# A change to a kernel

A Trainium2 kernel in Tile. Each change is traced through the code before it is run; then its result is given, and at the end why.

## The inputs

From the reference program:

~~~python
D_MODEL = 1024
BATCH = 1
SEQ = 256
DEPTH = 2
D_MIX = D_MODEL
D_LRU = 3 * D_MODEL // 8
D_RET = 3 * D_MODEL // 8
D_SSM = D_MIX - D_LRU - D_RET
LRU_HEADS = 6
LRU_BLOCK = D_LRU // LRU_HEADS
CONV_WIDTH = 4
LRU_C = 8.0
RET_HEADS = 6
RET_HEAD_DIM = D_RET // RET_HEADS
RET_CHUNK = 128
ROPE_BASE = 10000.0
SSM_GROUP = 16
SSM_GROUPS = D_SSM // SSM_GROUP
SSM_STATE = 64
D_FF = ((8 * D_MODEL // 3 + 255) // 256) * 256
N_IN = 2 * D_LRU + 4 * D_RET + D_SSM
SPLITS = (D_LRU, 2 * D_LRU, 2 * D_LRU + D_RET, 2 * D_LRU + 2 * D_RET,
          2 * D_LRU + 3 * D_RET, 2 * D_LRU + 4 * D_RET)
N_MOD = 9
DEEPNORM_ALPHA = (2.0 * DEPTH) ** 0.25
DEEPNORM_BETA = (8.0 * DEPTH) ** -0.25
MACARON_HALF = 0.5
LN_EPS = 1e-5
kernel_name = "hymba_style_lru_retention_s5_macaron_deepnorm"
F32 = jnp.float32
~~~

The reference program's inputs, by name, type and shape:

~~~text
x: float32 [1, 256, 1024]
c: float32 [1, 1024]
positions: int32 [1, 256]
ada_w: float32 [2, 1024, 9216]
ada_b: float32 [2, 9216]
ln_g: float32 [2, 3, 1024]
ln_b: float32 [2, 3, 1024]
ffn1_w1: float32 [2, 1024, 2816]
ffn1_w3: float32 [2, 1024, 2816]
ffn1_w2: float32 [2, 2816, 1024]
mix_w_in: float32 [2, 1024, 2560]
conv_w: float32 [2, 4, 384]
conv_b: float32 [2, 384]
lru_wa: float32 [2, 6, 64, 64]
lru_ba: float32 [2, 384]
lru_wx: float32 [2, 6, 64, 64]
lru_bx: float32 [2, 384]
lru_lam: float32 [2, 384]
ret_gn_g: float32 [2, 384]
ret_gn_b: float32 [2, 384]
ssm_lam_re: float32 [2, 16, 64]
ssm_lam_im: float32 [2, 16, 64]
ssm_log_step: float32 [2, 16]
ssm_b_re: float32 [2, 16, 64, 16]
ssm_b_im: float32 [2, 16, 64, 16]
ssm_c_re: float32 [2, 16, 16, 64]
ssm_c_im: float32 [2, 16, 16, 64]
ssm_d: float32 [2, 256]
ssm_w_glu: float32 [2, 256, 256]
ssm_b_glu: float32 [2, 256]
mix_w_out: float32 [2, 1024, 1024]
ffn2_w1: float32 [2, 1024, 2816]
ffn2_w3: float32 [2, 1024, 2816]
ffn2_w2: float32 [2, 2816, 1024]
~~~

## The kernel

This version passes the check below. Parts that the changes do not touch are left out, as marked.

~~~python
import math
from contextlib import ExitStack
import concourse.bass as bass
import concourse.tile as tile
from concourse import mybir
from concourse._compat import with_exitstack
F32 = mybir.dt.float32
F32R = mybir.dt.float32r
I32 = mybir.dt.int32
AF = mybir.ActivationFunctionType
ALU = mybir.AluOpType
PSUM = bass.MemoryType.PSUM
L, D, T, FF = 2, 1024, 256, 2816
KD = D // 128
H, DH, CH = 6, 64, 128
ALPHA = (2.0 * L) ** 0.25
EPS = 1e-5
MAGIC = 1.5 * 2.0 ** 23
TWO_PI = 2.0 * math.pi
PI_IN = 3.1415925
C_ID, C_MASK, C_QD, C_KD, C_INV, C_END = 0, 128, 896, 1280, 1286, 1318
R_LNG, R_LNB, R_CW, R_CB, R_BA, R_BX, R_LAM = 0, 24, 48, 60, 63, 66, 69
R_SD, R_BG, R_LR, R_LI, R_LS, R_C = 72, 74, 76, 84, 96, 104
def _cw_parts():
    import numpy as np
    parts, rest = [], TWO_PI
    for _ in range(3):
        m, e = math.frexp(rest)
        p = math.floor(m * 2 ** 11) / 2 ** 11 * 2.0 ** e
        parts.append(p)
        rest -= p
    parts.append(float(np.float32(rest)))
    return parts
CW = _cw_parts()
# ... lines 35 to 50 left out
FFN_SLOTS = 21
HB = 4
RB = 3
@with_exitstack
def trunk_kernel(ctx: ExitStack, tc: tile.TileContext, a: dict, cst: bass.AP, out: bass.AP):
    nc = tc.nc
    V, S, G, PE, SP = nc.vector, nc.scalar, nc.gpsimd, nc.tensor, nc.sync
    cp = ctx.enter_context(tc.tile_pool(name="cp", bufs=1))
    wp = ctx.enter_context(tc.tile_pool(name="wp", bufs=HB))
    s4 = ctx.enter_context(tc.tile_pool(name="s4", bufs=13))
    s2 = ctx.enter_context(tc.tile_pool(name="s2", bufs=12))
    sm = ctx.enter_context(tc.tile_pool(name="sm", bufs=8))
    pr = ctx.enter_context(tc.tile_pool(name="pr", bufs=4, space=PSUM))
    py = ctx.enter_context(tc.tile_pool(name="py", bufs=2, space=PSUM))
    dp = ctx.enter_context(tc.tile_pool(name="dp", bufs=1, space=bass.MemoryType.DRAM))
    def t4(shape, name, dt=F32):
        return s4.tile(shape, dt, tag="s4", name=name)
    def t2(shape, name, dt=F32):
        return s2.tile(shape, dt, tag="s2", name=name)
    def small(shape, name):
        return sm.tile(shape, F32, tag="sm", name=name)
    def tiny(shape, name):
        return sm.tile(shape, F32, tag="ti", name=name, bufs=10)
    def bank(name):
        return pr.tile([128, 512], F32, tag="r", name=name)
    def acc2(name):
        return py.tile([128, 1024], F32, tag="y", name=name)
    cs = cp.tile([128, C_END], F32, name="cs")
    ident = cs[:, C_ID:C_ID + 128]
    cond = cp.tile([128, KD], F32, name="cond")
    hpi = cp.tile([128, 1], F32, name="hpi")
    mhalf = cp.tile([128, 6], F32, name="mhalf")
    PT = cp.tile([128, L, 128], F32, name="PT")
    abT = cp.tile([128, L, 72], F32, name="abT")
    x_res = cp.tile([128, 2, D], F32, name="x_res")
    xTh = cp.tile([128, 2, KD, 128], F32R, name="xTh")
    xTl = cp.tile([128, 2, KD, 128], F32R, name="xTl")
    modFM = cp.tile([128, L, 12, KD], F32, name="modFM")
    SB = cp.tile([128, L, 3, 2, KD], F32, name="SB")
    rc = cp.tile([128, 2, 32], F32, name="rc")
    rs = cp.tile([128, 2, 2, 32], F32, name="rs")
    sp8 = cp.tile([128, 2, L, 3], F32, name="sp8")
    ssmq = cp.tile([128, L, 8, 3], F32, name="ssmq")
    cs8 = cp.tile([128, 2, L, 8, 8], F32, name="cs8")
    gates = cp.tile([128, 2, 3, 128], F32, name="gates")
    glu = cp.tile([128, 2, 256], F32, name="glu")
    gn = cp.tile([128, 2, 384], F32, name="gn")
    BT = cp.tile([128, 2, 2, 128], F32, name="BT")
    CT = cp.tile([128, 3, 8, 2, 16], F32, name="CT")
    gtd = {}
    def fm(l, row, n):
        return PT[:, l, row:row + n]
    def reduce_2pi(x, shape, nm, stages=2):
        k, kp = small(shape, nm + "k"), small(shape, nm + "p")
        for st in range(stages):
            u = 4096.0 if (stages == 2 and st == 0) else 1.0
            G.tensor_scalar(k, x, 1.0 / (TWO_PI * u), MAGIC, op0=ALU.mult, op1=ALU.add)
            G.tensor_scalar(k, k, MAGIC, None, op0=ALU.subtract)
            for p in CW:
                G.tensor_scalar(kp, k, -p * u, None, op0=ALU.mult)
                G.tensor_tensor(x, x, kp, op=ALU.add)
        G.tensor_scalar(x, x, PI_IN, -PI_IN, op0=ALU.min, op1=ALU.max)
    def cosine(dst, tmp, x):
        S.activation(tmp, x, AF.Abs)
        S.activation(dst, tmp, AF.Sin, bias=hpi, scale=-1.0)
    class Piece:
        def __init__(self, shape, src, nm, lo_eng):
            self.raw = wp.tile([128, 2048], F32, tag="raw", name=nm, bufs=RB)
            self.shape, self.nm, self.lo_eng = shape, nm, lo_eng
            n = shape[0] * shape[1]
            SP.dma_start(self.raw[:, :n].rearrange("p (k f) -> p k f", k=shape[0]), src)
        def convert(self):
            n = self.shape[0] * self.shape[1]
            hi = wp.tile([128, 2048], F32R, tag="wh", name=self.nm + "h")
            lo = wp.tile([128, 2048], F32R, tag="wl", name=self.nm + "l")
            S.copy(hi[:, :n], self.raw[:, :n])
            self.lo_eng.tensor_tensor(lo[:, :n], self.raw[:, :n], hi[:, :n].bitcast(F32), op=ALU.subtract)
            self.hi = hi[:, :n].rearrange("p (k f) -> p k f", k=self.shape[0])
            self.lo = lo[:, :n].rearrange("p (k f) -> p k f", k=self.shape[0])
    descs = []
    def add_desc(shape, src, nm, eng=None):
        descs.append((shape, src, nm, eng or V))
    def rows_k(w, r0, r1, c0, c1):
        return w[r0:r1, c0:c1].rearrange("(k p) f -> p k f", p=128)
    def ffn_descs(l, s):
        w1, w3, w2 = [a[f"ffn{1 if s == 0 else 2}_{n}"][l] for n in ("w1", "w3", "w2")]
        for c in range(5):
            for w, nm in ((w1, "w1"), (w3, "w3")):
                if l == s == 0 and (c == 0 or (c == 1 and nm == "w1")):
                    continue
                for h in range(2):
# ... lines 142 to 147 left out
        for w, nm in ((w1, "w1"), (w3, "w3")):
# ... lines 149 to 152 left out
    OUT_ORDER = [(0, 1), (6, 7), (2, 3), (4, 5)]
    def mixer_descs(l):
        win, wout = a["mix_w_in"][l], a["mix_w_out"][l]
        def cols(c0, nm, eng=None):
            add_desc([8, 256], rows_k(win, 0, D, c0, c0 + 256), f"{nm}{l}", eng)
# ... lines 158 to 170 left out
    st = {"next": 0, "live": 0}
    ready = []
    def load_next():
        ready.append(Piece(*descs[st["next"]]))
        st["next"] += 1
        st["live"] += 1
        return ready[-1]
    def pump():
        while st["live"] < HB and st["next"] < len(descs):
            load_next().convert()
    def take():
        if not ready:
            pump()
        return ready.pop(0)
    def release(n=1):
        st["live"] -= n
    evq, postq, finq, bgq, adaq, lateq = [], [], [], [], [], []
    rate = [0.0, 0.0]
    def run(q):
        items, q[:] = list(q), []
        for f in items:
            f()
    def set_bg(items, slots, wait=0):
        bgq.extend(items)
        rate[0] = len(bgq) / slots
        rate[1] = -wait * rate[0]
    def slot():
        run(evq)
        pump()
        rate[1] += rate[0]
        run(lateq)
        run(adaq)
        while rate[1] >= 1.0 and bgq:
            bgq.pop(0)()
            rate[1] -= 1.0
    def flush_bg():
        while bgq:
            bgq.pop(0)()
            run(adaq)
        run(adaq)
        run(lateq)
    def mm3(o, lh, ll, rh, rl, start, stop):
        PE.matmul(o, lh, rh, start=start, stop=False)
        PE.matmul(o, lh, rl, start=False, stop=False)
        PE.matmul(o, ll, rh, start=False, stop=stop)
    def add_cond(acc, raw, kk, first, on_v):
        ck = cond[:, kk:kk + 1]
        if first:
            S.activation(acc, raw, AF.Identity, scale=ck)
        elif on_v:
            V.scalar_tensor_tensor(out=acc, in0=raw, scalar=ck, in1=acc, op0=ALU.mult, op1=ALU.add)
        else:
            S.activation(raw, raw, AF.Identity, scale=ck)
            G.tensor_tensor(acc, acc, raw, op=ALU.add)
    def ada_vec(l, j, ring=False):
        box = {}
        def item(q):
            if ring:
                rr = wp.tile([128, 2048], F32, tag="raw", name=f"adar{l}_{j}_{q}", bufs=RB)
# ... lines 230 to 254 left out
        def join():
            G.tensor_tensor(box["a"], box["a"], box["g"], op=ALU.add)
            finq.append(fin)
        def fin():
            aa = box["a"]
            for h in range(2):
                ps = bank(f"adas{l}_{j}{h}")
                for k in range(4):
                    kk = 4 * h + k
                    PE.transpose(ps[:, k * 128:(k + 1) * 128], aa[:, kk * 128:(kk + 1) * 128], ident)
                V.tensor_reduce(modFM[:, l, j, 4 * h:4 * h + 4], ps.rearrange("p (k t) -> p k t", k=4),
                                axis=mybir.AxisListType.X, op=ALU.add)
            V.tensor_tensor(modFM[:, l, j, :], modFM[:, l, j, :], abT[:, l, 8 * j:8 * j + 8], op=ALU.add)
            if j % 3 == 2:
                finq.append(gate_row)
        def gate_row():
            pt = bank(f"gtt{l}_{j}")
            PE.transpose(pt[0:32, 0:128], modFM[:, l, j:j + 4, :].rearrange("p j k -> p (j k)"), ident)
            row = small([32, 128], f"gtr{l}_{j}")
            S.mul(row, pt[0:32, 0:128], 1.0 if j == 5 else 0.5)
            gtd[l, j // 3] = dp.tile([D], F32, name=f"gtd{l}_{j}")
            SP.dma_start(gtd[l, j // 3].rearrange("(k p) -> k p", p=128), row[0:8, :])
        return [lambda q=q: item(q) for q in range(4)]
    def ln_of(l, s):
        return (l, s - 1) if s else ((l - 1, 2) if l else None)
    def make_SB(l, s):
        sh, sc = modFM[:, l, 3 * s, :], modFM[:, l, 3 * s + 1, :]
        So, Bo = SB[:, l, s, 0, :], SB[:, l, s, 1, :]
        V.tensor_scalar(So, sc, 1.0, None, op0=ALU.add)
        prev = ln_of(l, s)
        if prev is None:
            V.tensor_copy(Bo, sh)
        else:
            pl, ps = prev
            V.tensor_tensor(Bo, So, fm(pl, R_LNB + 8 * ps, 8), op=ALU.mult)
            V.tensor_tensor(Bo, Bo, sh, op=ALU.add)
            V.tensor_tensor(So, So, fm(pl, R_LNG + 8 * ps, 8), op=ALU.mult)
# ... lines 292 to 307 left out
    def split_half(t, h, m):
        V.tensor_tensor(xTl[:, t, 4 * h:4 * h + 4, :], m, xTh[:, t, 4 * h:4 * h + 4, :].bitcast(F32), op=ALU.subtract)
    def to_features(l, s, t):
        pss = []
        for h in range(2):
            ps = bank(f"xt{l}{s}{t}{h}")
            for k in range(4):
                kk = 4 * h + k
                PE.transpose(ps[:, k * 128:(k + 1) * 128], x_res[:, t, kk * 128:(kk + 1) * 128], ident)
            pss.append(ps)
        ms = [scale_half(l, s, t, h, pss[h], (V, S)[h]) for h in range(2)]
        for h in range(2):
            split_half(t, h, ms[h])
    def bcast_row(src, nm):
        b = t4([128, D], nm)
        SP.dma_start(b, src.rearrange("(o f) -> o f", o=1).to_broadcast([128, D]))
        return b
    class End:
        def __init__(self, l, s, nxt):
            self.l, self.s, self.nxt = l, s, nxt
            self.gt = bcast_row(gtd[l, s], f"gt{l}{s}")
            self.g = bcast_row(a["ln_g"][l, s], f"lng{l}{s}")
            self.b = bcast_row(a["ln_b"][l, s], f"lnb{l}{s}")
        def norm(self, t, y):
            l, s = self.l, self.s
            xr = x_res[:, t, :]
            tm = t4([128, D], f"tm{l}{s}{t}")
            st_ = tiny([128, 2, 6], f"st{l}{s}{t}")
            V.tensor_tensor(tm, y, self.gt, op=ALU.mult)
            V.scalar_tensor_tensor(out=xr, in0=xr, scalar=ALPHA, in1=tm, op0=ALU.mult, op1=ALU.add)
            for h in range(2):
                V.bn_stats(st_[:, h, :], xr[:, h * 512:(h + 1) * 512])
            mv = tiny([128, 2], f"mv{l}{s}{t}")
            V.bn_aggr(mv, st_)
            rstd = tiny([128, 1], f"rstd{l}{s}{t}")
            V.tensor_scalar(mv[:, 1:2], mv[:, 1:2], EPS, None, op0=ALU.add)
            G.tensor_tensor(rstd, mv[:, 1:2], mhalf[:, 0:1], op=ALU.pow)
            nm = tiny([128, 1], f"nm{l}{s}{t}")
            V.scalar_tensor_tensor(out=nm, in0=mv[:, 0:1], scalar=-1.0, in1=rstd, op0=ALU.mult, op1=ALU.mult)
            V.tensor_scalar(xr[:, 0:512], xr[:, 0:512], mv[:, 0:1], rstd, op0=ALU.subtract, op1=ALU.mult)
            S.activation(xr[:, 512:1024], xr[:, 512:1024], AF.Identity, bias=nm, scale=rstd)
            if self.nxt is None:
                for h in range(2):
                    hs = slice(h * 512, (h + 1) * 512)
                    V.tensor_tensor(xr[:, hs], xr[:, hs], self.g[:, hs], op=ALU.mult)
                    V.tensor_tensor(xr[:, hs], xr[:, hs], self.b[:, hs], op=ALU.add)
                    SP.dma_start(out[0, t * 128:(t + 1) * 128, hs], xr[:, hs])
        def features(self, t):
            if self.nxt is None:
                return
            to_features(*self.nxt, t)
            xr = x_res[:, t, :]
            G.tensor_tensor(xr, xr, self.g, op=ALU.mult)
            G.tensor_tensor(xr, xr, self.b, op=ALU.add)
    def ffn(l, s, nxt, xT1, late, begin=None):
        widths = [512] * 5 + [256]
        y = []
        h1, h3, hb, sl, gT = {}, {}, {}, {}, {}
        def up(ps, t, p, ks, n):
            for k in ks:
                kk = k % p.hi.shape[1]
                mm3(ps[:, :n], xTh[:, t, k, :], xTl[:, t, k, :], p.hi[:, kk, :], p.lo[:, kk, :], k == 0, k == KD - 1)
        def silu(c, t):
            n = widths[c]
            sl[t] = t2([128, 512], f"sl{l}{s}{c}{t}")
            S.activation(sl[t][:, :n], h1[t][:, :n], AF.Silu)
        def gate(c, t):
            n = widths[c]
            g = sl[t]
            V.tensor_tensor(g[:, :n], h3[t][:, :n], g[:, :n], op=ALU.mult)
            postq.append(lambda: trans(c, t, g))
        def trans(c, t, g):
            n = widths[c]
            ps = bank(f"gp{l}{s}{c}{t}")
            for k in range(n // 128):
                PE.transpose(ps[:, k * 128:(k + 1) * 128], g[:, k * 128:(k + 1) * 128], ident)
            def evac():
                gh = t2([128, 512], f"gh{l}{s}{c}{t}", F32R)
                gl = t2([128, 512], f"gl{l}{s}{c}{t}", F32R)
                S.copy(gh[:, :n], ps[:, :n])
                V.tensor_tensor(gl[:, :n], ps[:, :n], gh[:, :n].bitcast(F32), op=ALU.subtract)
                gT[c, t] = (gh, gl)
            evq.append(evac)
        def down(c, t, p, i):
            gh, gl = gT[c, t]
            for kk in range(2):
                k = 2 * i + kk
                ks = slice(k * 128, (k + 1) * 128)
                for h in range(2):
                    hs = slice(h * 512, (h + 1) * 512)
                    mm3(y[t][:, hs], gh[:, ks], gl[:, ks], p.hi[:, kk, hs], p.lo[:, kk, hs],
                        c == 0 and k == 0, c == 5 and k == 1)
# ... lines 400 to 469 left out
        for t in range(2):
            if t:
                slot()
            h1[t] = bank(f"h1{l}{s}5{t}")
            up(h1[t], t, p[0], range(8), 256)
            h3[t] = bank(f"h3{l}{s}5{t}")
            up(h3[t], t, p[1], range(8), 256)
            run(postq)
            evq.append(lambda t=t: (silu(5, t), gate(5, t)))
            if t:
                release(2)
        slot()
        q = [take() for _ in range(2)]
        down(4, 0, q[0], 0)
        run(postq)
        run(evq)
        down(4, 0, q[1], 1)
# ... lines 487 to 499 left out
        release()
        end.norm(1, y[1])
        return lambda: end.features(1)
    def rotary_tables():
        posi = sm.tile([128, 2, 1], I32, tag="posi", name="posi", bufs=1)
        SP.dma_start(posi, a["positions"].rearrange("b (t p o) -> p (b t) o", p=128, o=1))
        posf = tiny([128, 2], "posf")
        ang, ca = small([128, 2, 32], "ang"), small([128, 2, 32], "ca")
        def angles():
            V.tensor_copy(posf, posi[:, :, 0])
            for t in range(2):
                V.tensor_scalar(ang[:, t, :], cs[:, C_INV:C_END], posf[:, t:t + 1], None, op0=ALU.mult)
            reduce_2pi(ang, [128, 2, 32], "ang")
            lateq.append(sines)
        def sines():
            cosine(rc, ca, ang)
            S.activation(rs[:, :, 1, :], ang, AF.Sin)
            S.mul(rs[:, :, 0, :], rs[:, :, 1, :], -1.0)
        lateq.append(angles)
    def lru_params():
        lam = PT[:, :, R_LAM:R_LAM + 3]
        nl, e, z, z2, p = [tiny([128, L, 3], f"lp{i}") for i in range(5)]
        G.tensor_scalar(nl, lam, -1.0, None, op0=ALU.mult)
        def exps():
            S.activation(e, lam, AF.Abs)
            S.activation(e, e, AF.Exp, scale=-1.0)
            lateq.append(series)
        def series():
            V.tensor_scalar(z, e, 2.0, None, op0=ALU.add)
            V.reciprocal(z, z)
            G.tensor_tensor(z, z, e, op=ALU.mult)
            G.tensor_tensor(z2, z, z, op=ALU.mult)
            G.tensor_scalar(p, z2, 1.0 / 17.0, None, op0=ALU.mult)
            for n in (15, 13, 11, 9, 7, 5, 3):
                G.tensor_scalar(p, p, 1.0 / n, None, op0=ALU.add)
                G.tensor_tensor(p, p, z2, op=ALU.mult)
            G.tensor_scalar(p, p, 1.0, 2.0, op0=ALU.add, op1=ALU.mult)
            G.tensor_tensor(p, p, z, op=ALU.mult)
            G.tensor_scalar(nl, nl, 0.0, None, op0=ALU.max)
            G.tensor_tensor(nl, nl, p, op=ALU.add)
            G.tensor_scalar(sp8[:, 0], nl, 8.0, None, op0=ALU.mult)
            G.tensor_scalar(sp8[:, 1], nl, -8.0, None, op0=ALU.mult)
        lateq.append(exps)
    def ssm_steps():
        lr, li = PT[:, :, R_LR:R_LR + 8], PT[:, :, R_LI:R_LI + 8]
        sh = [128, L, 8]
        mag, er, ei = ssmq[:, :, :, 0], ssmq[:, :, :, 1], ssmq[:, :, :, 2]
        box = {}
        def angles():
            dt, x, thv = tiny(sh, "sdt"), tiny(sh, "sx"), small(sh, "sth")
            S.activation(dt, PT[:, :, R_LS:R_LS + 8], AF.Exp)
            G.tensor_tensor(x, lr, dt, op=ALU.mult)
            G.tensor_tensor(thv, li, dt, op=ALU.mult)
            reduce_2pi(thv, sh, "sth")
            an, cav = small([128, L, 8, 8], "san"), small([128, L * 64], "sca")
            for n in range(8):
                G.tensor_scalar(an[:, :, :, n], thv, float(2 ** n), None, op0=ALU.mult)
            av = an.rearrange("p l j n -> p (l j n)")
            reduce_2pi(av, [128, L * 64], "san", stages=1)
            def sines():
                cosine(cs8[:, 0].rearrange("p l j n -> p (l j n)"), cav, av)
                S.activation(cs8[:, 1].rearrange("p l j n -> p (l j n)"), av, AF.Sin)
                S.activation(mag, x, AF.Exp)
                lateq.append(steps)
            lateq.append(lambda: lateq.append(sines))
        def steps():
            zr, zi, den, d2 = [tiny(sh, f"sz{i}") for i in range(4)]
            V.tensor_tensor(den, lr, lr, op=ALU.mult)
            V.tensor_tensor(d2, li, li, op=ALU.mult)
            V.tensor_tensor(den, den, d2, op=ALU.add)
            V.reciprocal(den, den)
            G.tensor_tensor(zr, mag, cs8[:, 0, :, :, 0], op=ALU.mult)
            G.tensor_tensor(zi, mag, cs8[:, 1, :, :, 0], op=ALU.mult)
            G.tensor_scalar(zr, zr, 1.0, None, op0=ALU.subtract)
            G.tensor_tensor(er, zr, lr, op=ALU.mult)
            G.tensor_tensor(d2, zi, li, op=ALU.mult)
            G.tensor_tensor(er, er, d2, op=ALU.add)
            G.tensor_tensor(er, er, den, op=ALU.mult)
            G.tensor_tensor(ei, zi, lr, op=ALU.mult)
            G.tensor_tensor(d2, zr, li, op=ALU.mult)
            G.tensor_tensor(ei, ei, d2, op=ALU.subtract)
            G.tensor_tensor(ei, ei, den, op=ALU.mult)
        angles()
    class MixParams:
        pass
    def mix_params(l, P):
        box = {}
        def load():
            for w, nm in enumerate(("lru_wa", "lru_wx")):
                for par in range(2):
                    SP.dma_start(gates[par * 64:par * 64 + 64, w, :, par * 64:par * 64 + 64],
                                 a[nm][l].rearrange("(j g) i o -> i j g o", g=2)[:, :, par, :])
            SP.dma_start(glu, a["ssm_w_glu"][l].rearrange("(k p) f -> p k f", p=128))
            for i, nm in enumerate(("ret_gn_g", "ret_gn_b")):
                SP.dma_start(gn[:, i, :], a[nm][l].rearrange("(o f) -> o f", o=1).to_broadcast([128, 384]))
            ld = t4([128, 3, 256], f"ldp{l}")
            wk = t4([128, 4, 256], f"wkp{l}")
            box["b"] = ld[:, 0, :].rearrange("p (i j h) -> p i j h", i=2, h=16)
            for i, nm in enumerate(("ssm_b_re", "ssm_b_im")):
                SP.dma_start(box["b"][:, i], a[nm][l].rearrange("(j g) s h -> (g s) j h", g=2))
            box["c"] = []
            for i, nm in enumerate(("ssm_c_re", "ssm_c_im")):
                cn = ld[:, 1 + i, :].rearrange("p (u d s) -> p u d s", u=2, d=2)
                src = a[nm][l].rearrange("(u g) h s -> (g h) u s", u=2)
                for d in range(2):
                    SP.dma_start(cn[:, :, d, :], src)
                box["c"].append(cn)
            box["E"] = [wk[:, i, :].rearrange("p (j g h) -> p j g h", g=2, h=16) for i in range(2)]
            box["p"] = [wk[:, 2 + i, :].rearrange("p (i j h) -> p i j h", i=2, h=16) for i in range(2)]
            for i in range(2):
                G.memset(box["E"][i], 0.0)
        def b_coef():
            bb = box["b"]
# ... lines 613 to 642 left out
        def table_start():
            P.tcs = [t4([128, 8, 128], f"tc{l}"), t4([128, 8, 128], f"ts{l}")]
            G.memset(P.tcs[0][:, :, 0:1], 1.0)
            G.memset(P.tcs[1][:, :, 0:1], 0.0)
# ... lines 647 to 660 left out
        def table_decay():
            mg = t4([128, 8, 128], f"mg{l}")
            G.tensor_copy(mg, ssmq[:, l, :, 0:1].to_broadcast([128, 8, 128]))
            G.memset(mg[:, :, 0:1], 0.0)
            P.mg = mg
            P.mag = ssmq[:, l, :, 0:1]
            P.e128 = (cs8[:, 0, l, :, 7:8], cs8[:, 1, l, :, 7:8])
        def t_a():
            table_start()
            for n in range(5):
                table_step(n)
        return [load, b_coef, t_a, lambda: table_step(5), lambda: table_step(6), table_decay]
    def mixer(l, P, nxt, xT1, bg1, bg2):
        qk = [t4([128, 12, 64], f"qk{l}{t}") for t in range(2)]
        zq = [None, None]
        def mm_t(o, t, p):
            for k in range(KD):
                mm3(o, xTh[:, t, k, :], xTl[:, t, k, :], p.hi[:, k, :], p.lo[:, k, :], k == 0, k == KD - 1)
        def mm_f(o, p, cc):
            w = slice(cc * 128, (cc + 1) * 128)
            for k in range(KD):
                mm3(o, p.hi[:, k, w], p.lo[:, k, w], xTh[:, :, k, :], xTl[:, :, k, :], k == 0, k == KD - 1)
        def rot(t, c):
            zc = zq[t][:, c * 384:c * 384 + 384].rearrange("p (h r i) -> p h r i", r=2, i=32)
            cb = rc[:, t, :].rearrange("p (a b i) -> p a b i", a=1, b=1).to_broadcast([128, 6, 2, 32])
            A = t2([128, 6, 2, 32], f"ra{l}{t}{c}")
            B = t2([128, 6, 2, 32], f"rb{l}{t}{c}")
            V.tensor_tensor(A, zc, cb, op=ALU.mult)
            for r in range(2):
                sb = rs[:, t, r, :].rearrange("p (a i) -> p a i", a=1).to_broadcast([128, 6, 32])
                V.tensor_tensor(B[:, :, r, :], zc[:, :, 1 - r, :], sb, op=ALU.mult)
            G.tensor_tensor(qk[t][:, 6 * c:6 * c + 6, :].rearrange("p h (r i) -> p h r i", r=2), A, B, op=ALU.add)
# ... lines 693 to 719 left out
        def lru_in(i):
            bl[i] = bank(f"bl{l}{i}")
            p = take()
            for cc in range(2):
                mm_f(bl[i][:, cc * 256:(cc + 1) * 256], p, cc)
            release()
        def conv(j):
            S.activation(uc[:, j, :], up[:, j, 0:256], AF.Identity, bias=fm(l, R_CB + j, 1), scale=fm(l, R_CW + j, 1))
            for k in range(1, 4):
                V.scalar_tensor_tensor(out=uc[:, j, :], in0=up[:, j, k:k + 256], scalar=fm(l, R_CW + 3 * k + j, 1),
                                       in1=uc[:, j, :], op0=ALU.mult, op1=ALU.add)
        bb = [None] * 8
        def bu_mm(*js):
            for j in js:
                bb[j] = bank(f"bu{l}{j}")
                rr = slice(32 * (j % 4), 32 * (j % 4) + 32)
                for i in range(2):
                    PE.matmul(bb[j][:, i * 256:i * 256 + 256], BT[rr, i, j // 4, :], us[rr, j // 4, :])
# ... lines 738 to 780 left out
        def zq1(i):
            mm_t(zq[1][:, i * 256:(i + 1) * 256], 1, p[i])
            release()
# ... lines 784 to 816 left out
        def ret_T(t):
            for w_, dst, nm in ((0, qT, "qT"), (1, kT, "kT")):
                tp = bank(f"qkt{l}{t}{w_}")
                for i in range(3):
                    PE.transpose(tp[:, i * 128:(i + 1) * 128],
                                 qk[t][:, 6 * w_ + 2 * i:6 * w_ + 2 * i + 2, :].rearrange("p h d -> p (h d)"), ident)
                dst[t] = t2([128, 384], f"{nm}{l}{t}")
                S.copy(dst[t], tp[:, 0:384])
                if t == 1 and w_ == 0:
                    V.tensor_tensor(qTd, tp[:, 0:384], cs[:, C_QD:C_KD], op=ALU.mult)
        def ret_scores(t):
            sc = acc2(f"sc{l}{t}")
            for h in range(H):
                ph = slice((h % 2) * 64, (h % 2) * 64 + 64)
                hc = slice((h // 2) * 128, (h // 2) * 128 + 128)
                sc0 = (h % 2) * 512 + (h // 2) * 128
                PE.matmul(sc[:, sc0:sc0 + 128], kT[t][ph, hc], qT[t][ph, hc])
            pm[t] = t4([128, 2, 384], f"pm{l}{t}")
            for rr in range(2):
                V.tensor_tensor(pm[t][:, rr, :], sc[:, rr * 512:rr * 512 + 384],
                                cs[:, C_MASK + rr * 384:C_MASK + rr * 384 + 384], op=ALU.mult)
# ... lines 838 to 858 left out
        av = t4([128, 3, 256], f"av{l}")
# ... lines 860 to 862 left out
        V.tensor_tensor(iu, iu, uc, op=ALU.mult)
        S.activation(uc, av, AF.Square)
        V.scalar_tensor_tensor(out=r, in0=uc, scalar=1.0, in1=r, op0=ALU.add, op1=ALU.mult)
# ... lines 866 to 884 left out
        V.tensor_tensor(iu, iu, r, op=ALU.mult)
# ... lines 886 to 888 left out
        V.tensor_tensor(hs, hs, gl, op=ALU.mult)
        def put(k0, nk, src, ts=range(2)):
            for t in ts:
                hi = xTh[:, t, k0:k0 + nk, :]
                sv = src[:, :, t * 128:(t + 1) * 128]
                S.copy(hi, sv)
                V.tensor_tensor(xTl[:, t, k0:k0 + nk, :], sv, hi.bitcast(F32), op=ALU.subtract)
# ... lines 896 to 905 left out
        def ret_out(t):
            o = bank(f"o{l}{t}")
            if t == 1:
                for i in range(3):
                    PE.matmul(o[:, i * 128:(i + 1) * 128], qTd[:, i * 128:(i + 1) * 128],
                              kv[:, i].rearrange("p r e -> p (r e)"), start=(i == 0), stop=False)
            for h in range(H):
                hd = slice(h * 64, (h + 1) * 64)
                PE.matmul(o[:, hd], pm[t][:, h % 2, (h // 2) * 128:(h // 2) * 128 + 128], vv[t][:, hd],
                          start=(t == 0), stop=(t == 0 or h == H - 1))
            ov[t] = o[:, 0:384].rearrange("p (h d) -> p h d", d=64)
# ... lines 917 to 929 left out
        def gn_b(t):
            dv, var = dvs[t], vars_[t]
            V.tensor_tensor(dv, dv, var.to_broadcast([128, 6, 64]), op=ALU.mult)
            dvf = dv.rearrange("p h d -> p (h d)")
            G.tensor_tensor(dvf, dvf, gn[:, 0, :], op=ALU.mult)
            G.tensor_tensor(dvf, dvf, gn[:, 1, :], op=ALU.add)
        def ret_put(t):
            dvf = dvs[t].rearrange("p h d -> p (h d)")
            tp = bank(f"yrt{l}{t}")
            for i in range(3):
                PE.transpose(tp[:, i * 128:(i + 1) * 128], dvf[:, i * 128:(i + 1) * 128], ident)
            hi = xTh[:, t, 3:6, :]
            tv = tp[:, 0:384].rearrange("p (k t) -> p k t", k=3)
            S.copy(hi, tv)
            V.tensor_tensor(xTl[:, t, 3:6, :], tv, hi.bitcast(F32), op=ALU.subtract)
# ... lines 945 to 971 left out
        V.tensor_tensor(sg, sg, ys, op=ALU.mult)
# ... lines 973 to 980 left out
        def outp(t, p, n, first, last):
            for i, k in enumerate(OUT_ORDER[n]):
                for h in range(2):
                    hs_ = slice(h * 512, (h + 1) * 512)
                    mm3(y[t][:, hs_], xTh[:, t, k, :], xTl[:, t, k, :], p.hi[:, i, hs_], p.lo[:, i, hs_],
                        first and i == 0, last and i == 1)
# ... lines 987 to 1006 left out
        end.norm(1, y[1])
        return lambda: end.features(1)
    row_tiles = {}
    def param_loads():
        r = row_tiles["r"] = t4([128, L, 128], "rows")
        ls = row_tiles["ls"] = tiny([128, L, 2, 1], "lsrow")
        G.memset(r, 0.0)
        todo = []
        for row, nm, n in ((R_LNG, "ln_g", 24), (R_LNB, "ln_b", 24), (R_CW, "conv_w", 12)):
            todo.append((r[row:row + n, :, :], a[nm].rearrange("l s (k p) -> (s k) l p", p=128)))
        for row, nm, n in ((R_CB, "conv_b", 3), (R_BA, "lru_ba", 3), (R_BX, "lru_bx", 3), (R_LAM, "lru_lam", 3),
                           (R_SD, "ssm_d", 2), (R_BG, "ssm_b_glu", 2)):
            todo.append((r[row:row + n, :, :], a[nm].rearrange("l (k p) -> k l p", p=128)))
        for row, nm in ((R_LR, "ssm_lam_re"), (R_LI, "ssm_lam_im")):
            todo.append((r[row:row + 8, :, :], a[nm].rearrange("l (j g) s -> j l (g s)", g=2)))
        todo.append((ls[R_LS:R_LS + 8], a["ssm_log_step"].rearrange("l (j g o) -> j l g o", g=2, o=1)))
        return [lambda o=o, i=i: SP.dma_start(o, i) for o, i in todo]
    def param_transposes():
        r, ls = row_tiles["r"], row_tiles["ls"]
        V.tensor_copy(r[R_LS:R_LS + 8].rearrange("j l (g s) -> j l g s", g=2),
                      ls[R_LS:R_LS + 8].to_broadcast([8, L, 2, 64]))
        pt = bank("pt")
        for l in range(L):
            PE.transpose(pt[:, l * 128:(l + 1) * 128], r[:, l, :], ident)
        S.copy(PT.rearrange("p l r -> p (l r)"), pt[:, 0:L * 128])
    def ada_bias_load():
        r = row_tiles["a"] = t4([128, L, 128], "arows")
        G.memset(r, 0.0)
        SP.dma_start(r[0:72, :, :], a["ada_b"].rearrange("l (k p) -> k l p", p=128))
    def ada_bias_transpose():
        pt = bank("pta")
        for l in range(L):
            PE.transpose(pt[:, l * 128:(l + 1) * 128], row_tiles["a"][:, l, :], ident)
        S.copy(abT, pt[:, 0:L * 128].rearrange("p (l r) -> p l r", l=L)[:, :, 0:72])
    SECTIONS = [(0, 2), (2, 2), (4, 2), (6, 2)]
    G_SHARE = [4, 5, 5, 5]
    class StartPiece:
        def __init__(self, nm, nk, srcs):
            self.nm, self.nk = nm, nk
            self.raw = wp.tile([128, 2048], F32, tag="raw", name=nm, bufs=RB)
            self.hi = wp.tile([128, 2048], F32R, tag="wh", name=nm + "h")
            self.lo = wp.tile([128, 2048], F32R, tag="wl", name=nm + "l")
            for i, src in enumerate(srcs):
                SP.dma_start(self.part(self.raw, i), src)
        def part(self, x, i):
            n = self.nk * 512
            return x[:, i * n:(i + 1) * n].rearrange("p (k f) -> p k f", k=self.nk)
        def convert(self, i, eng):
            raw, hi, lo = [self.part(x, i) for x in (self.raw, self.hi, self.lo)]
            S.copy(hi, raw)
            eng.tensor_tensor(lo, raw, hi.bitcast(F32), op=ALU.subtract)
    def begin(hs):
        w1, w3 = a["ffn1_w1"][0], a["ffn1_w3"][0]
        cfm = tiny([128, KD, 1], "cfm")
        SP.dma_start(cfm, a["c"].rearrange("b (k p o) -> p (b k) o", p=128, o=1))
        SP.dma_start(ident, cst[:, C_ID:C_ID + 128])
        ada_bias_load()
        G.memset(mhalf, -0.5)
        G.memset(hpi, math.pi / 2)
        cth = tiny([128, KD], "cth")
        S.activation(cth, cfm[:, :, 0], AF.Tanh, scale=0.5)
        V.scalar_tensor_tensor(out=cond, in0=cth, scalar=1.0, in1=cfm[:, :, 0], op0=ALU.add, op1=ALU.mult)
        V.tensor_scalar(cond, cond, 0.5, None, op0=ALU.mult)
        xs = [t4([128, D], f"xs{t}") for t in range(2)]
        secs, params = [], param_loads()
        def load_section(n):
            k0, nk = SECTIONS[n]
            f0, f1 = k0 * 128, (k0 + nk) * 128
            raws = []
            for j in range(2):
                for q in range(2):
                    raw = t4([128, 4, f1 - f0], f"adaf{n}{j}{q}")
                    SP.dma_start(raw, rows_k(a["ada_w"][0], q * 512, q * 512 + 512, j * D + f0, j * D + f1))
                    raws += [raw[:, k, :] for k in range(4)]
                    if n and params:
                        params.pop(0)()
            if n == 0:
                for t in range(2):
                    SP.dma_start(x_res[:, t, :], a["x"][0, t * 128:(t + 1) * 128, :])
            p0 = StartPiece(f"ws{n}0", nk, [rows_k(w, f0, f1, 0, 512) for w in (w1, w3)])
            p1 = StartPiece(f"ws{n}1", nk, [rows_k(w1, f0, f1, 512, 1024)])
# ... lines 1088 to 1090 left out
        def ada_g(n):
            raws, _, _, _, acg = secs[n]
            for kk in range(G_SHARE[n]):
                add_cond(acg, raws[kk], kk, kk == 0, False)
# ... lines 1095 to 1097 left out
        for n, (k0, nk) in enumerate(SECTIONS):
            nf = nk * 128
            raws, p0, p1, acc, acg = secs[n]
            if n + 1 < len(SECTIONS):
                load_section(n + 1)
            todo = [[(0, kk) for kk in range(G_SHARE[n], 8)], [(1, kk) for kk in range(8)]]
            while todo[0] or todo[1]:
                for c in todo[:1] if n == 0 and todo[0] else todo:
                    if c:
                        j, kk = c.pop(0)
                        if kk == (0 if j else G_SHARE[n]):
                            V.tensor_scalar(acc[:, j, :], raws[8 * j + kk], cond[:, kk:kk + 1], None, op0=ALU.mult)
# ... lines 1110 to 1114 left out
            def x_trans(t):
                xt.append(acc2(f"xt{t}"))
                for k in range(KD):
                    PE.transpose(xt[t][:, k * 128:(k + 1) * 128], x_res[:, t, k * 128:(k + 1) * 128], ident)
            if n == 0:
                x_trans(0)
                S.copy(xs[0], xt[0])
                ps = bank("adas0")
            else:
                ps = acc2(f"adas{n}")
            for j in range(2):
                for k in range(nk):
                    src = acg if j == 0 and G_SHARE[n] == 8 else acc[:, j, :]
                    PE.transpose(ps[:, (j * nk + k) * 128:(j * nk + k + 1) * 128], src[:, k * 128:(k + 1) * 128], ident)
            if n == 0:
                x_trans(1)
            else:
                products(2, 1)
            p0.convert(0, G)
            if 0 < n < len(SECTIONS) - 1:
                ada_g(n + 1)
            if n == 0:
                S.copy(xs[1], xt[1])
                ha = acc2("h1001")
                hs[2].update({t: ha[:, t * 512:(t + 1) * 512] for t in range(2)})
                hs[0].update({t: bank(f"h1000{t}") for t in range(2)})
                hs[1].update({t: bank(f"h3000{t}") for t in range(2)})
            mo = modFM[:, 0, 0:2, k0:k0 + nk]
            V.tensor_reduce(mo, ps[:, 0:2 * nf].rearrange("p (j k t) -> p j k t", j=2, k=nk),
                            axis=mybir.AxisListType.X, op=ALU.add)
            V.tensor_tensor(mo, mo, abT[:, 0, 0:16].rearrange("p (j k) -> p j k", j=2)[:, :, k0:k0 + nk], op=ALU.add)
            V.tensor_scalar(SB[:, 0, 0, 0, k0:k0 + nk], modFM[:, 0, 1, k0:k0 + nk], 1.0, None, op0=ALU.add)
            ms = []
            for t in range(2):
                m = t2([128, nk, 128], f"m{n}{t}")
                for k in range(nk):
# ... lines 1151 to 1154 left out
                    else:
                        S.activation(m[:, k, :], sk, AF.Identity, bias=Bk, scale=Sk)
                (S.copy if t else V.tensor_copy)(xTh[:, t, k0:k0 + nk, :], m)
                ms.append(m)
            for t in range(2):
                sec = (slice(None), t, slice(k0, k0 + nk))
                V.tensor_tensor(xTl[sec], ms[t], xTh[sec].bitcast(F32), op=ALU.subtract)
            p0.convert(1, V)
            p1.convert(0, G)
            if n == 0:
                ada_g(1)
            if n == len(SECTIONS) - 1:
                for _ in range(2):
                    load_next()
            def products(i0, ni, n=n, k0=k0, nk=nk, p0=p0, p1=p1):
                for t in range(2):
                    for i in range(i0, i0 + ni):
                        p, pi = ((p0, 0), (p0, 1), (p1, 0))[i]
                        hi, lo = p.part(p.hi, pi), p.part(p.lo, pi)
                        for k in range(nk):
                            kk = k0 + k
                            mm3(hs[i][t], xTh[:, t, kk, :], xTl[:, t, kk, :], hi[:, k, :], lo[:, k, :],
                                kk == 0, kk == KD - 1)
# ... lines 1178 to 1182 left out
        products(2, 1)
        for p in list(ready):
            p.convert()
        postq.append(param_transposes)
        SP.dma_start(cs[:, C_MASK:C_END], cst[:, C_MASK:C_END])
    with tc.manual_schedule():
        Ps = [MixParams() for _ in range(L)]
        def ada(*mods, ring=False):
            return [f for l, j in mods for f in ada_vec(l, j, ring=ring)]
        def attach(items, extra):
            return [(lambda f=f, g=extra.get(i): (f(), g and g())) for i, f in enumerate(items)]
        def ffn_late(*todo):
            def f():
                run(finq)
                for x in todo:
                    make_SB(*x)
            return f
        nxt_feat = None
        for l in range(L):
            mp = mix_params(l, Ps[l])
            if l == 0:
                av = ada((0, 2), (0, 3), (0, 4), (0, 6))
                extra = {3: rotary_tables, 4: lru_params,
                         5: ssm_steps, 6: mp[0], 9: mp[1], 10: mp[2], 11: mp[3], 13: mp[4], 14: mp[5]}
                bg = attach(av, extra)
            else:
                bg = attach(ada((1, 3), (1, 4), (1, 6), (1, 7)), {2: mp[0], 4: mp[1], 6: mp[2], 8: mp[3], 10: mp[4], 12: mp[5]})
            set_bg(bg, *((FFN_SLOTS - 2, 2) if l == 0 else (FFN_SLOTS,)))
            nxt_feat = ffn(l, 0, (l, 1), nxt_feat, ffn_late((l, 1)), None if l else begin)
            nxt_feat = mixer(l, Ps[l], (l, 2), nxt_feat, ada((l, 5), ring=True),
                             ada((0, 7), ring=True) if l == 0 else [])
            if l == 0:
                bg = ada((0, 8), (1, 0), (1, 1), (1, 2))
                todo = [(1, 0)]
            else:
                bg, todo = ada((1, 8)), []
            set_bg(bg, FFN_SLOTS if l == 0 else 10)
            nxt_feat = ffn(l, 2, (l + 1, 0) if l + 1 < L else None, nxt_feat, ffn_late(*todo))
_INS = ['x', 'c', 'positions', 'ada_w', 'ada_b', 'ln_g', 'ln_b', 'ffn1_w1', 'ffn1_w3', 'ffn1_w2',
        'mix_w_in', 'conv_w', 'conv_b', 'lru_wa', 'lru_ba', 'lru_wx', 'lru_bx', 'lru_lam',
# ... lines 1223 to 1225 left out
def kernel(**inputs):
# ... lines 1227 to 1231 left out
    for name in _INS:
        v = np.ascontiguousarray(inputs[name])
        arrays[f"in_{name}_dram"] = v
        aps[name] = nc.dram_tensor(f"in_{name}_dram", v.shape, mybir.dt.from_np(v.dtype), kind="ExternalInput").ap()
    c = _consts()
    arrays["in_cst_dram"] = c
    cst = nc.dram_tensor("in_cst_dram", c.shape, F32, kind="ExternalInput").ap()
    out = nc.dram_tensor("out_0_dram", (1, T, D), F32, kind="ExternalOutput").ap()
# ... lines 1240 to 1244 left out
~~~

## The check

Each version is built for the chip and then run in the instruction-level simulator with its race detector on. The run must end, and the outputs must be finite and agree with the reference within bounds. A version can fail by a data race, a semaphore race, a deadlock, NaN or inf, wrong values, a read of memory that it has not written, or a refusal by the build. The simulator fills memory that was never written with NaN and refuses most reads of bytes that still belong to an earlier tile. Tile gives a tile its slot at its first write; tiles of one tag take their slots in the order in which the code first writes them, while other ready work may be reordered; a deadlock over slots is found when the kernel is built.

## Change 1, to the kernel above

~~~diff
--- before.py
+++ after.py
@@ -100,16 +100,13 @@
     gtd = {}
     def fm(l, row, n):
         return PT[:, l, row:row + n]
-    def reduce_2pi(x, shape, nm, stages=2):
-        k, kp = small(shape, nm + "k"), small(shape, nm + "p")
-        for st in range(stages):
-            u = 4096.0 if (stages == 2 and st == 0) else 1.0
-            G.tensor_scalar(k, x, 1.0 / (TWO_PI * u), MAGIC, op0=ALU.mult, op1=ALU.add)
-            G.tensor_scalar(k, k, MAGIC, None, op0=ALU.subtract)
-            for p in CW:
-                G.tensor_scalar(kp, k, -p * u, None, op0=ALU.mult)
-                G.tensor_tensor(x, x, kp, op=ALU.add)
-        G.tensor_scalar(x, x, PI_IN, -PI_IN, op0=ALU.min, op1=ALU.max)
+    def reduce_turns(x, k, u):
+        V.tensor_scalar(k, x, 1.0 / (TWO_PI * u), MAGIC, op0=ALU.mult, op1=ALU.add)
+        V.tensor_scalar(k, k, MAGIC, None, op0=ALU.subtract)
+        for p in CW:
+            V.scalar_tensor_tensor(out=x, in0=k, scalar=-p * u, in1=x, op0=ALU.mult, op1=ALU.add)
+    def clamp_pi(x):
+        V.tensor_scalar(x, x, PI_IN, -PI_IN, op0=ALU.min, op1=ALU.max)
     def cosine(dst, tmp, x):
         S.activation(tmp, x, AF.Abs)
         S.activation(dst, tmp, AF.Sin, bias=hpi, scale=-1.0)
@@ -500,86 +497,82 @@
         release()
         end.norm(1, y[1])
         return lambda: end.features(1)
-    def rotary_tables():
-        posi = sm.tile([128, 2, 1], I32, tag="posi", name="posi", bufs=1)
-        SP.dma_start(posi, a["positions"].rearrange("b (t p o) -> p (b t) o", p=128, o=1))
-        posf = tiny([128, 2], "posf")
-        ang, ca = small([128, 2, 32], "ang"), small([128, 2, 32], "ca")
-        def angles():
-            V.tensor_copy(posf, posi[:, :, 0])
-            for t in range(2):
-                V.tensor_scalar(ang[:, t, :], cs[:, C_INV:C_END], posf[:, t:t + 1], None, op0=ALU.mult)
-            reduce_2pi(ang, [128, 2, 32], "ang")
-            lateq.append(sines)
-        def sines():
-            cosine(rc, ca, ang)
-            S.activation(rs[:, :, 1, :], ang, AF.Sin)
-            S.mul(rs[:, :, 0, :], rs[:, :, 1, :], -1.0)
-        lateq.append(angles)
-    def lru_params():
-        lam = PT[:, :, R_LAM:R_LAM + 3]
-        nl, e, z, z2, p = [tiny([128, L, 3], f"lp{i}") for i in range(5)]
-        G.tensor_scalar(nl, lam, -1.0, None, op0=ALU.mult)
-        def exps():
-            S.activation(e, lam, AF.Abs)
-            S.activation(e, e, AF.Exp, scale=-1.0)
-            lateq.append(series)
-        def series():
-            V.tensor_scalar(z, e, 2.0, None, op0=ALU.add)
-            V.reciprocal(z, z)
-            G.tensor_tensor(z, z, e, op=ALU.mult)
-            G.tensor_tensor(z2, z, z, op=ALU.mult)
-            G.tensor_scalar(p, z2, 1.0 / 17.0, None, op0=ALU.mult)
-            for n in (15, 13, 11, 9, 7, 5, 3):
-                G.tensor_scalar(p, p, 1.0 / n, None, op0=ALU.add)
-                G.tensor_tensor(p, p, z2, op=ALU.mult)
-            G.tensor_scalar(p, p, 1.0, 2.0, op0=ALU.add, op1=ALU.mult)
-            G.tensor_tensor(p, p, z, op=ALU.mult)
-            G.tensor_scalar(nl, nl, 0.0, None, op0=ALU.max)
-            G.tensor_tensor(nl, nl, p, op=ALU.add)
-            G.tensor_scalar(sp8[:, 0], nl, 8.0, None, op0=ALU.mult)
-            G.tensor_scalar(sp8[:, 1], nl, -8.0, None, op0=ALU.mult)
-        lateq.append(exps)
-    def ssm_steps():
+    pb = {}
+    def param_exps():
+        e, dt, x = [small([128, L, n], f"pe{i}") for i, n in enumerate((3, 8, 8))]
+        mag = ssmq[:, :, :, 0]
+        S.activation(e, PT[:, :, R_LAM:R_LAM + 3], AF.Abs)
+        S.activation(e, e, AF.Exp, scale=-1.0)
+        S.activation(dt, PT[:, :, R_LS:R_LS + 8], AF.Exp)
+        G.tensor_tensor(x, PT[:, :, R_LR:R_LR + 8], dt, op=ALU.mult)
+        S.activation(mag, x, AF.Exp)
+        pb.update(e=e, dt=dt)
+    def param_steps():
         lr, li = PT[:, :, R_LR:R_LR + 8], PT[:, :, R_LI:R_LI + 8]
         sh = [128, L, 8]
-        mag, er, ei = ssmq[:, :, :, 0], ssmq[:, :, :, 1], ssmq[:, :, :, 2]
-        box = {}
         def angles():
-            dt, x, thv = tiny(sh, "sdt"), tiny(sh, "sx"), small(sh, "sth")
-            S.activation(dt, PT[:, :, R_LS:R_LS + 8], AF.Exp)
-            G.tensor_tensor(x, lr, dt, op=ALU.mult)
-            G.tensor_tensor(thv, li, dt, op=ALU.mult)
-            reduce_2pi(thv, sh, "sth")
-            an, cav = small([128, L, 8, 8], "san"), small([128, L * 64], "sca")
+            ang, k = small([128, 64 + 8 * L], "ang"), small([128, 128], "angk")
+            pb.update(ang=ang, k=k)
+            posf = tiny([128, 2], "posf")
+            V.tensor_copy(posf, pb["posi"][:, :, 0])
+            for t in range(2):
+                V.tensor_scalar(ang[:, 32 * t:32 * t + 32], cs[:, C_INV:C_END], posf[:, t:t + 1], None, op0=ALU.mult)
+            V.tensor_tensor(ang[:, 64:].rearrange("p (l j) -> p l j", l=L), li, pb["dt"], op=ALU.mult)
+            reduce_turns(ang, k[:, 0:64 + 8 * L], 4096.0)
+        def angles2():
+            ang = pb["ang"]
+            reduce_turns(ang, pb["k"][:, 0:64 + 8 * L], 1.0)
+            clamp_pi(ang)
+        def powers():
+            th = pb["ang"][:, 64:].rearrange("p (l j) -> p l j", l=L)
+            an = pb["an"] = small([128, 8 * L * 8], "san")
+            av = an.rearrange("p (l j n) -> p l j n", l=L, n=8)
             for n in range(8):
-                G.tensor_scalar(an[:, :, :, n], thv, float(2 ** n), None, op0=ALU.mult)
-            av = an.rearrange("p l j n -> p (l j n)")
-            reduce_2pi(av, [128, L * 64], "san", stages=1)
-            def sines():
-                cosine(cs8[:, 0].rearrange("p l j n -> p (l j n)"), cav, av)
-                S.activation(cs8[:, 1].rearrange("p l j n -> p (l j n)"), av, AF.Sin)
-                S.activation(mag, x, AF.Exp)
-                lateq.append(steps)
-            lateq.append(lambda: lateq.append(sines))
-        def steps():
+                V.tensor_scalar(av[:, :, :, n], th, float(2 ** n), None, op0=ALU.mult)
+            reduce_turns(an, pb["k"], 1.0)
+            clamp_pi(an)
+        def sines():
+            ang, ca, an, cav = pb["ang"], small([128, 64], "ca"), pb["an"], small([128, 128], "sca")
+            rf = ang[:, 0:64].rearrange("p (t i) -> p t i", t=2)
+            cosine(cs8[:, 0].rearrange("p l j n -> p (l j n)"), cav, an)
+            S.activation(cs8[:, 1].rearrange("p l j n -> p (l j n)"), an, AF.Sin)
+            cosine(rc, ca.rearrange("p (t i) -> p t i", t=2), rf)
+            S.activation(rs[:, :, 1, :], rf, AF.Sin)
+            S.mul(rs[:, :, 0, :], rs[:, :, 1, :], -1.0)
+        def factors():
+            mag, er, ei = ssmq[:, :, :, 0], ssmq[:, :, :, 1], ssmq[:, :, :, 2]
             zr, zi, den, d2 = [tiny(sh, f"sz{i}") for i in range(4)]
             V.tensor_tensor(den, lr, lr, op=ALU.mult)
             V.tensor_tensor(d2, li, li, op=ALU.mult)
             V.tensor_tensor(den, den, d2, op=ALU.add)
             V.reciprocal(den, den)
-            G.tensor_tensor(zr, mag, cs8[:, 0, :, :, 0], op=ALU.mult)
-            G.tensor_tensor(zi, mag, cs8[:, 1, :, :, 0], op=ALU.mult)
-            G.tensor_scalar(zr, zr, 1.0, None, op0=ALU.subtract)
-            G.tensor_tensor(er, zr, lr, op=ALU.mult)
-            G.tensor_tensor(d2, zi, li, op=ALU.mult)
-            G.tensor_tensor(er, er, d2, op=ALU.add)
-            G.tensor_tensor(er, er, den, op=ALU.mult)
-            G.tensor_tensor(ei, zi, lr, op=ALU.mult)
-            G.tensor_tensor(d2, zr, li, op=ALU.mult)
-            G.tensor_tensor(ei, ei, d2, op=ALU.subtract)
-            G.tensor_tensor(ei, ei, den, op=ALU.mult)
-        angles()
+            V.tensor_tensor(zr, mag, cs8[:, 0, :, :, 0], op=ALU.mult)
+            V.tensor_tensor(zi, mag, cs8[:, 1, :, :, 0], op=ALU.mult)
+            V.tensor_scalar(zr, zr, 1.0, None, op0=ALU.subtract)
+            V.tensor_tensor(er, zr, lr, op=ALU.mult)
+            V.tensor_tensor(ei, zi, lr, op=ALU.mult)
+            V.tensor_tensor(d2, zi, li, op=ALU.mult)
+            V.tensor_tensor(zr, zr, li, op=ALU.mult)
+            V.tensor_tensor(er, er, d2, op=ALU.add)
+            V.tensor_tensor(ei, ei, zr, op=ALU.subtract)
+            V.tensor_tensor(er, er, den, op=ALU.mult)
+            V.tensor_tensor(ei, ei, den, op=ALU.mult)
+        def softplus():
+            lam, e = PT[:, :, R_LAM:R_LAM + 3], pb["e"]
+            nl, z, z2, p = [tiny([128, L, 3], f"lp{i}") for i in range(4)]
+            V.tensor_scalar(nl, lam, -1.0, 0.0, op0=ALU.mult, op1=ALU.max)
+            V.tensor_scalar(z, e, 2.0, None, op0=ALU.add)
+            V.reciprocal(z, z)
+            V.tensor_tensor(z, z, e, op=ALU.mult)
+            V.tensor_tensor(z2, z, z, op=ALU.mult)
+            V.tensor_scalar(p, z2, 1.0 / 17.0, None, op0=ALU.mult)
+            for n in (15, 13, 11, 9, 7, 5, 3):
+                V.scalar_tensor_tensor(out=p, in0=p, scalar=1.0 / n, in1=z2, op0=ALU.add, op1=ALU.mult)
+            V.scalar_tensor_tensor(out=p, in0=p, scalar=1.0, in1=z, op0=ALU.add, op1=ALU.mult)
+            V.scalar_tensor_tensor(out=nl, in0=p, scalar=2.0, in1=nl, op0=ALU.mult, op1=ALU.add)
+            V.tensor_scalar(sp8[:, 0], nl, 8.0, None, op0=ALU.mult)
+            V.tensor_scalar(sp8[:, 1], nl, -8.0, None, op0=ALU.mult)
+        return [angles, angles2, powers, sines, factors, softplus]
     class MixParams:
         pass
     def mix_params(l, P):
@@ -1019,13 +1012,14 @@
             todo.append((r[row:row + n, :, :], a[nm].rearrange("l (k p) -> k l p", p=128)))
         for row, nm in ((R_LR, "ssm_lam_re"), (R_LI, "ssm_lam_im")):
             todo.append((r[row:row + 8, :, :], a[nm].rearrange("l (j g) s -> j l (g s)", g=2)))
+        pb["posi"] = sm.tile([128, 2, 1], I32, tag="posi", name="posi", bufs=1)
+        todo.append((pb["posi"], a["positions"].rearrange("b (t p o) -> p (b t) o", p=128, o=1)))
         todo.append((ls[R_LS:R_LS + 8], a["ssm_log_step"].rearrange("l (j g o) -> j l g o", g=2, o=1)))
         return [lambda o=o, i=i: SP.dma_start(o, i) for o, i in todo]
-    def param_transposes():
+    def param_transposes(pt):
         r, ls = row_tiles["r"], row_tiles["ls"]
         V.tensor_copy(r[R_LS:R_LS + 8].rearrange("j l (g s) -> j l g s", g=2),
                       ls[R_LS:R_LS + 8].to_broadcast([8, L, 2, 64]))
-        pt = bank("pt")
         for l in range(L):
             PE.transpose(pt[:, l * 128:(l + 1) * 128], r[:, l, :], ident)
         S.copy(PT.rearrange("p l r -> p (l r)"), pt[:, 0:L * 128])
@@ -1078,8 +1072,9 @@
                     raw = t4([128, 4, f1 - f0], f"adaf{n}{j}{q}")
                     SP.dma_start(raw, rows_k(a["ada_w"][0], q * 512, q * 512 + 512, j * D + f0, j * D + f1))
                     raws += [raw[:, k, :] for k in range(4)]
-                    if n and params:
-                        params.pop(0)()
+                    for f in params[:2 if n else 0]:
+                        f()
+                        params.pop(0)
             if n == 0:
                 for t in range(2):
                     SP.dma_start(x_res[:, t, :], a["x"][0, t * 128:(t + 1) * 128, :])
@@ -1130,6 +1125,9 @@
                 x_trans(1)
             else:
                 products(2, 1)
+            if n == len(SECTIONS) - 1:
+                param_transposes(ps[:, 512:1024])
+                param_exps()
             p0.convert(0, G)
             if 0 < n < len(SECTIONS) - 1:
                 ada_g(n + 1)
@@ -1183,7 +1181,6 @@
         products(2, 1)
         for p in list(ready):
             p.convert()
-        postq.append(param_transposes)
         SP.dma_start(cs[:, C_MASK:C_END], cst[:, C_MASK:C_END])
     with tc.manual_schedule():
         Ps = [MixParams() for _ in range(L)]
@@ -1202,8 +1199,8 @@
             mp = mix_params(l, Ps[l])
             if l == 0:
                 av = ada((0, 2), (0, 3), (0, 4), (0, 6))
-                extra = {3: rotary_tables, 4: lru_params,
-                         5: ssm_steps, 6: mp[0], 9: mp[1], 10: mp[2], 11: mp[3], 13: mp[4], 14: mp[5]}
+                extra = dict(enumerate(param_steps()))
+                extra.update({6: mp[0], 9: mp[1], 10: mp[2], 11: mp[3], 13: mp[4], 14: mp[5]})
                 bg = attach(av, extra)
             else:
                 bg = attach(ada((1, 3), (1, 4), (1, 6), (1, 7)), {2: mp[0], 4: mp[1], 6: mp[2], 8: mp[3], 10: mp[4], 12: mp[5]})
~~~

### Trace

1. The diff, hunk by hunk:
 - `reduce_2pi` (on G, with tiles `k` and `kp`) becomes `reduce_turns(x, k, u)` and `clamp_pi` on V.
 - `rotary_tables`, `lru_params` and `ssm_steps` go. `param_exps` (S and G) and `param_steps` (six items) replace them, with the dict `pb` and tags `sm` and `ti`.
 - `posi` is created in `param_loads` and its DMA joins `todo`.
 - `param_transposes` takes `pt` as an argument and no longer takes a bank of tag `r`.
 - `load_section` pops two parameter loads per raw DMA.
 - At n == 3, `param_transposes(ps[:, 512:1024])` and `param_exps()` are called. The `postq` entry goes.
 - `extra` puts the six items at indices 0 to 5.

2. Reduction arithmetic. Does the fused form give other values? Old: `kp = k * (-p*u)`, then `x = x + kp`. New: `scalar_tensor_tensor(out=x, in0=k, scalar=-p * u, in1=x, op0=mult, op1=add)`. VectorE computes in fp32, so the same product and sum arise. The MAGIC add and its subtraction remain two instructions with `k` stored between them, so the rounding step survives. Old stages=2 was u=4096 then u=1 then clamp; new `angles` uses 4096, and `angles2` uses 1.0 and clamps. `powers` uses 1.0 and clamps, as stages=1 did. The values hold.

3. Shapes. `ang` is [128, 64 + 8*2] = [128, 80]. Columns 0:32 and 32:64 are written for t=0 and 1, and 64:80 by the product of `li` [128,2,8] and `dt` [128,2,8]. All 80 are written before `reduce_turns(ang, k[:, 0:80], 4096.0)`. `san` has 8*2*8 = 128 columns, viewed as l=2, j=8, n=8; the loop over n=0..7 writes them all, at scales 1, 2, ..., 128. `pb["k"]` is 128 wide, and its first operation in `powers` is a full write, so columns 80:128 are not read unwritten. `cs8[:, 0]` flattens l j n to 128 in the same order. `rf` is [128,2,32], matching `rc` and `rs[:, :, 1, :]`.

4. Parameter load count. `todo` holds 3 + 6 + 2 + 1 (posi) + 1 (log step) = 13. `for f in params[:2 if n else 0]` walks a copy, and each trip pops the head, which is the f just called. Section 0: none. Section 1: four raw DMAs, 8 loads. Section 2: 2, 2, 1, 0, the last 5. Section 3: none left. `load_section(2)` is called in iteration n=1, so all 13 DMAs are issued before iteration n=3. Under the old rate of one per raw DMA the 12 loads ended in section 3, so both ends meet. Every row is loaded before the transposes.

5. Rows into PT. `G.memset(r, 0.0)` covers all 128 partitions before the DMAs. `V.tensor_copy(r[R_LS:R_LS + 8]...)` has input and output both starting at partition 96. PE then transposes `r[:, l, :]` for l = 0 and 1. The S copy reads `pt[:, 0:256]`, exactly what the transposes wrote. Tile tracks these accesses across V, PE and S.

6. PSUM placement. Does the parameter transpose disturb another group? At n=3 `ps = acc2("adas3")` is 1024 fp32, two banks. The modulation transposes take j*2+k = 0..3, columns 0:512, bank 0. The parameter transposes take columns 512:640 and 640:768, bank 1. The Trainium skill's PSUM page limits a `first_mm` clear to the one 2 KiB bank holding the output, so neither bank 0 nor the accumulating `hs` banks lose bits. `ha` is the other `y` tile. V reduces `ps[:, 0:2 * nf]`, bank 0, while S reads bank 1, so there is no bank conflict; Tile would order a shared bank anyway.

7. Could an engine queue wait on itself? At n=3, PE waits for V's copy, whose inputs are DMAs issued from SP two iterations earlier. Those DMAs need only `rows` and `lsrow`; `rows` already took its slot at the memset. Then S waits on PE, G's `x = lr*dt` waits on S, and S's `mag` waits on G. Everything each of these needs stands earlier in code order. The last reader of `rows` moves earlier, so an `s4` slot is freed sooner, and one tile of tag `r` fewer is requested.

8. Tag `sm`, 8 buffers. First writes in order: `pe0`, `pe1`, `pe2` in `begin`; `ang`, `angk` in item 0; `san` in item 2; `sca`, `ca` in item 3. That is 8, so even with no release they fit. `e` is held until `softplus` at item 5. A `gtr` row comes from `gate_row`, which sits on `finq`, issued at a place partly left out. `run(finq)` needs the joins of `ada_vec`, and (0,2) joins at its items' end, no earlier than item 3; by then `pe1`, `pe2` and `angk` have had their last readers. Whether `item` takes `small` tiles is left out. The largest tile is still 128 floats, so space does not grow.

9. Tag `ti`, 10 buffers: `cfm`, `cth` and `lsrow` are dead after `begin`, then `posf`, four `sz`, four `lp`. Nothing here outlives its own item. Old code held five `lp`, `sdt` and `sx` across items, so the pressure falls.

10. Who writes before the first read? `cs[:, C_INV:C_END]` is read in item 0, earlier than the old item 3. Its DMA is the last line of `begin`. Item 0 also runs after an `ada_vec` item, and `slot` is what pops the queue. Rate is 16/19 with start -32/19, so no item goes before the fourth slot. The call of `begin` in `ffn` is left out, but `hs` is filled there for chunk 0. `pb["dt"]`, `pb["e"]` and `pb["posi"]` are set in `begin`, and `hpi` too.

11. Consumers. `factors` at item 4 reads `mag` from `param_exps` and `cs8` from item 3, then writes `er` and `ei`; `mp[1]` is at item 9 and the tables at 10 onward. `sp8` is done at item 5; `rc` and `rs` at item 3, before the mixer. Are the factors right after the reorder? er = (zr*lr + zi*li)*den, and `zr` is overwritten by zr*li only after er took zr*lr. ei = (zi*lr - zr*li)*den. Same as before.

12. Softplus. `nl = max(-lam, 0)` in one instruction. The loop gives (p + 1/n)*z2 for 15 down to 3; then (p+1)*z, then 2p + nl. The old form was (p+1)*2*z + nl. The factor 2 is exact, so it is equal.

13. Legality: new V operations take SBUF inputs starting at partition 0, with immediate or [128,1] scalars. The G product in `param_exps` touches SBUF only. No printed line still names `reduce_2pi`, `rotary_tables` or `bank("pt")`.

14. Weighing: no fault was followed to a failure. The riskiest new access is the parameter transposes in the upper half of `adas3`, closed by `ps[:, 512:1024]` being a separate bank from `ps[:, 0:2 * nf]`. Next is the early item 0 read of `cs`, which follows the DMA ending `begin`. Residual risk lies in left-out lines. The forecast is a pass.

Verdict before the run: it passes the check (chance of passing: 88 in 100).

### Result

The version passed the check.

## Why change 1 passed

A near version deadlocked:

~~~text
DeadlockException: Deadlock detected!
Tile w30011_544 (needed by I-545, InstDMACopy from kernel.py::118) is waiting for a slot of tag 'raw' of pool 'wp' (bufs=3); all of that tag's slots are held by w30010_542, ws30_389, ws31_394.
Tile pt_511 (needed by I-512, InstMatmult from kernel.py::1025) is waiting for a slot of tag 'r' of pool 'pr' (bufs=4); all of that tag's slots are held by h10000_219, h10001_220, h30000_221, h30001_222.
If the tiles on a line above must be live at the same time, raise bufs= for their tag or give some of them another tag.
  line 1238, in kernel: with tile.TileContext(nc) as tc:
~~~

From that version to this one:

~~~diff
--- before.py
+++ after.py
@@ -1017,9 +1017,8 @@
         todo.append((ls[R_LS:R_LS + 8], a["ssm_log_step"].rearrange("l (j g o) -> j l g o", g=2, o=1)))
         return [lambda o=o, i=i: SP.dma_start(o, i) for o, i in todo]
-    def param_transposes():
+    def param_transposes(pt):
         r, ls = row_tiles["r"], row_tiles["ls"]
         V.tensor_copy(r[R_LS:R_LS + 8].rearrange("j l (g s) -> j l g s", g=2),
                       ls[R_LS:R_LS + 8].to_broadcast([8, L, 2, 64]))
-        pt = bank("pt")
         for l in range(L):
             PE.transpose(pt[:, l * 128:(l + 1) * 128], r[:, l, :], ident)
@@ -1128,5 +1127,5 @@
                 products(2, 1)
             if n == len(SECTIONS) - 1:
-                param_transposes()
+                param_transposes(ps[:, 512:1024])
                 param_exps()
             p0.convert(0, G)
~~~

The weak point is where the parameter transposes get PSUM at `n == len(SECTIONS) - 1`. Tag `r` has `bufs=4`, and since section 0 the four slots hold `hs[0]` and `hs[1]`, two token halves each. These sums stop only at `kk == KD - 1`, in section 3, whose products stand after the call.

The near version called `bank("pt")` there. Its message shows `pt_511` waiting while `h10000_219`, `h10001_220`, `h30000_221` and `h30001_222` hold every slot. The PE transposes stand ahead of the products that would finish those sums, so no slot could come free. The `raw` wait is likely a consequence: its holders `ws30_389` and `ws31_394` are converted after the call.

`param_transposes(ps[:, 512:1024])` asks for no new slot. For n > 0, `ps = acc2(...)` has 1024 columns. The modulation transposes use j*2+k = 0..3, columns 0:512; the parameters use 512:768, in the second 2 KiB bank. The PSUM page says a `first_mm` clear stays in its own bank.

The deciding rule, from the message and the stated slot rule, is that a tile needs a free slot of its tag at its first write. The kernel before the change kept `bank("pt")` but deferred it by `postq.append(param_transposes)` to after `begin`; the `run(postq)` that served it is in left-out lines.

On a chip. No chip run of this version is shown, and a pass in the simulator leaves that open.

The trace in hindsight. The forecast was right. Step 6 decided it: two banks for `adas3`, columns 0:512 against 512:768, and no new tile. One detail of step 9 is false: of the old `ti` tiles it names, only `nl`, `e` and `sx` stayed live from one queued function to a later one. `sdt` was used only inside `angles`, and `z`, `z2` and `p` were first written and last read inside `series`. Its conclusion is not harmed, since the new code carries none of its `ti` tiles between items. The gap is in step 7, which notes "one tile of tag `r` fewer is requested" but never counts that all four slots are held at that point, the very risk the near run shows; step 14 ranks the bank question and the early read of `cs`, not this one. The pass settles the slot doubts of steps 8 and 9 for this build, and the early read of `cs` in step 10. Step 8 on `item`, and step 10 on the call of `begin`, leaned on left-out lines.

To carry over. When work that takes a PSUM tile is moved into a stretch with open accumulations, count the slots of its tag that those sums hold and check whether their last matmul stands after the new first write. Borrowing part of a live tile avoids the slot; its columns should hold nothing still needed and lie in a bank where no accumulation is open then.
